# A change to a kernel

A Trainium2 kernel in raw Bass. Each change is traced through the code before it is run; then its result is given, and at the end why.

## The inputs

From the reference program:

~~~python
D_MODEL = 1024
BATCH = 1
SEQ = 256
DEPTH = 2
HG_HEADS = 4
HG_DK = 128
HG_DV = 128
HG_F = HG_HEADS * HG_DK
HG_V = HG_HEADS * HG_DV
HG_CHUNK = 64
SB_HEADS = 8
SB_DH = 64
SB_W = SB_HEADS * SB_DH
SB_BLOCK = 128
PEER_HEADS = 8
PEER_NKEYS = 128
PEER_N = PEER_NKEYS * PEER_NKEYS
PEER_DKEY = 128
PEER_TOPK = 16
PEER_TOK_BLOCK = 16
DN_ALPHA = (2.0 * DEPTH) ** 0.25
DN_BETA = (8.0 * DEPTH) ** -0.25
LN_EPS = 1e-5
RMS_EPS = 1e-6
IN_SIZES = (HG_F, HG_F, HG_V, HG_V, SB_W, SB_W, SB_W, D_MODEL, D_MODEL)
IN_WIDTH = sum(IN_SIZES)
IN_SPLITS = tuple(int(s) for s in np.cumsum(IN_SIZES)[:-1])
GRID_W = 64
CTX_LEN = 256
N_MIXERS = 2
N_HEADS = 16
N_KV_HEADS = 4
HEAD_DIM = D_MODEL // N_HEADS
GROUP = N_HEADS // N_KV_HEADS
Q_DIM = N_HEADS * HEAD_DIM
KV_DIM = N_KV_HEADS * HEAD_DIM
WINDOW = 128
BLOCK = 128
ROPE_THETA = 10000.0
ROPE_QUARTER = HEAD_DIM // 4
CONV_WIDTH = 3
D_FF = 2816
N_MOD = 9
NEG_INF = -1e30
HALF_STEP = 0.5
_drawn_inputs = setup_inputs
def setup_inputs(seed=0):
    out = dict(first_inputs(seed))
    for name, value in second_inputs(seed + 1).items():
        if name != "x":
            out[name + "_2"] = value
    return out
def setup_inputs(seed=0):
    import zlib
    import numpy as np
    out = dict(_drawn_inputs(seed))
    spreads = {}
    factors = {'b_ada': 4.563, 'lb_logits': 8.0, 'hg_norm_g': 32.316, 'attn_sink_2': 8.0}
    for name, (base, spread) in spreads.items():
        noise = np.random.default_rng([zlib.crc32(name.encode()), seed]).standard_normal(out[name].shape)
        drawn = base * np.exp(spread * noise) if base else spread * noise
        out[name] = jnp.asarray(drawn.astype(out[name].dtype))
    for name, factor in factors.items():
        out[name] = (out[name] * factor).astype(out[name].dtype)
    return out
~~~

## The kernel

This version passes the check below. Parts that the changes do not touch are left out, as marked.

~~~python
import math
from contextlib import ExitStack
import numpy as np
import concourse.bass as bass
from concourse import mybir
F32 = mybir.dt.float32
U32 = mybir.dt.uint32
F32R = mybir.dt.float32r
ALU = mybir.AluOpType
ACT = mybir.ActivationFunctionType
AX_X = mybir.AxisListType.X
P = 128
D = 1024
KC = D // P
SEQ = 256
TT = SEQ // P
# ... lines 17 to 20 left out
HG_HEADS = 4
SB_HEADS = 8
SB_DH = 64
PEER_HEADS = 8
TOPK = 16
# ... lines 26 to 35 left out
QUARTER = 1024
# ... lines 37 to 43 stand in the diff
V_C, V_C2, V_CCTX, V_BADA = 0, 8, 16, 24
V_BMOD = 0
# ... lines 46 to 49 left out
class Signal:
    def __init__(self, sem):
        self.sem = sem
        self.base = 0
    def at(self, k):
        return self.base + k
class Steps:
    def __init__(self, eng, count):
        self.eng, self.count, self.n = eng, count, count.base
    def tick(self, ins):
        ins.then_inc(self.count.sem, 1)
        self.n += 1
        self.count.base = self.n
    def wait(self):
        self.eng.wait_ge(self.count.sem, self.n)
    def link(self, ins):
        self.tick(ins)
        self.wait()
    def loop(self, turns, per_turn, body):
        start = self.n
        with self.eng.Fori(0, turns) as i:
            self.n = start + i * per_turn
            body(i)
        self.n = self.count.base = start + turns * per_turn
# ... lines 74 to 96 left out
    def __init__(self, name, n, chunks, cols, source, split, first, index, last, run, off):
        self.name, self.n, self.each, self.cols, self.last = name, n, chunks, cols, last
        self.source, self.split, self.first, self.index = source, split, first, index
        self.run, self.off = run, off
# ... lines 101 to 111 left out
    def __init__(self, order, landed_before):
        self.order, self.landed_before, self.tiles = order, landed_before, 0
class WeightStream:
    SLOTS = 4
    def __init__(self, raw, hi, lo, whole, landed, hi_made, lo_made, used, whole_used):
        self.raw, self.hi, self.lo, self.whole = raw, hi, lo, whole
        self.landed, self.hi_made, self.lo_made = landed, hi_made, lo_made
        self.used, self.whole_used = used, whole_used
        self.groups = []
        self.now = 0
        self.order = []
        self.held_by = []
        self.latest = [None] * self.SLOTS
        self.issued = 0
    def add(self, name, n, chunks, cols, source, split=True, last=None, deep=False):
        first = len(self.order)
# ... lines 128 to 152 left out
    def group(self, after=0):
        at = self.now + after
# ... lines 155 to 171 left out
        at = g.starts(t, 2 * half)
        cols = slice((c0 - at) * g.cols, (c1 - at) * g.cols)
# ... lines 174 to 178 left out
        slot, _ = g.place(t, j, turn)
# ... lines 180 to 228 left out
        before = self.groups[self.groups.index(g) - 1]
# ... lines 230 to 241 left out
        g, t, slot, _ = tile
# ... lines 243 to 268 left out
        first, step = cols.start // 512, cols.step // 512
# ... lines 270 to 280 left out
        unit, at = 2 * t + c0 // 4, c0 % 4
# ... lines 282 to 287 left out
def _build(nc, ctx, a, out):
    def sb(name, shape, dt=F32):
        return ctx.enter_context(nc.sbuf_tensor(name, shape, dt))
    def signal(name):
        return Signal(ctx.enter_context(nc.semaphore(name)))
# ... lines 293 to 299 left out
    y_tok = sb("y_tok", [P, TT, D])
# ... lines 301 to 303 left out
    columns_in = sb("columns", [P, COLUMNS])
    vcol = columns_in[:, 0:4 * P].rearrange("p (g n) -> p g n", g=4)
# ... lines 306 to 315 stand in the diff
    scol = sb("scol", [P, KC])
    bcol = sb("bcol", [P, KC])
# ... lines 318 to 321 left out
    rows = sb("rows", [P, 3, D])
    context_kT = sb("context_kT", [P, 4, SEQ])
    context_v = sb("context_v", [P, TT, NKV * HD])
    ps = ctx.enter_context(nc.psum_tensor("ps", [P, 4, 1024], F32))
    arena, parts, side, first_home = None, None, None, None
# ... lines 327 to 329 left out
    def begin_parts(name, size, dt=F32R, side_size=0):
        nonlocal parts, side, first_home
        inner.close()
        side, first_home = None, None
        if side_size:
            side = inner.enter_context(nc.sbuf_tensor(f"side_{name}", [P, side_size], F32))
# ... lines 336 to 338 left out
        if size:
            parts = inner.enter_context(nc.sbuf_tensor(f"parts_{name}", [P, size], dt))
    def begin_stretch(name, arena_size, parts_size, side_size=0):
        nonlocal arena
        inner.close()
        outer.close()
        arena = outer.enter_context(nc.sbuf_tensor(f"arena_{name}", [P, arena_size], F32))
        begin_parts(name, parts_size, F32R, side_size)
    def carve(*shapes, of=None):
        whole = arena if of is None else of
        at, out_ = 0, []
# ... lines 350 to 364 left out
    unit_free = [signal(f"unit_free_{u}") for u in range(2)]
    vec_step = signal("vec_step")
# ... lines 367 to 370 left out
    late_loaded = signal("late_loaded")
    stored = signal("stored")
    pe_done = signal("pe_done")
    vec_ready = signal("vec_ready")
    act_ready = signal("act_ready")
# ... lines 376 to 380 left out
    cols_ready = signal("cols_ready")
# ... lines 382 to 388 left out
    sb_scored = signal("stick_scores_made")
# ... lines 390 to 396 stand in the diff
    keys_copied = signal("keys_copied")
# ... lines 398 to 451 left out
    weights = WeightStream(raw, w_hi, w_lo, w_whole, halves_landed, hi_made, lo_made, used, whole_used)
# ... lines 453 to 489 left out
        at = MOD_BESIDE * l
# ... lines 491 to 509 left out
    with nc.Block(no_gpsimd_drain=True) as block:
# ... lines 511 to 517 left out
        def _(act):
            act.wait_ge(columns_loaded.sem, 16)
            act.wait_ge(vec_ready.sem, vec_ready.at(1))
# ... lines 521 to 523 left out
        @block.vector
# ... lines 525 to 530 stand in the diff
            v.link(dve.tensor_tensor(lbcol[:, 1, 0, :], vcol[:, 3, V_LB:V_LB + 4],
                                     vcol[:, 3, V_LB + 4:V_LB + 8], ALU.subtract))
            for u in range(2):
                dve.memset(stat[:, u:u + 1], 0.0).then_inc(unit_free[u].sem, 1)
# ... lines 535 to 583 left out
    def project_features(pe, t, bank, x_parts, j=None, turn=None, arrive=None, chunk_arrives=None):
# ... lines 585 to 637 left out
    def project_tokens(pe, t, place, x_parts, arrive=None, chunk_arrives=None):
# ... lines 639 to 679 left out
    def strip_products(pe, unit, start, part, chunks, columns=cond, opens=True):
        for c in range(chunks):
            k = start + c
            at = STRIP * (k % STRIPS)
            mm = pe.matmul(ps[at:at + STRIP, unit, 0:512], columns[:, k, :], part[:, c, :],
                           start=opens and k < STRIPS, stop=k >= KC - STRIPS,
                           skip_group_check=True)
        return mm
    def ada_modulation(l):
        n = ADA_FIRST
        dst, bias = adacol[:, l, :], vcol[:, 0, V_BADA + 48 * l:V_BADA + 48 * (l + 1)]
# ... lines 691 to 693 left out
        with nc.Block(no_gpsimd_drain=True) as block:
# ... lines 695 to 701 stand in the diff
            @block.tensor
# ... lines 703 to 751 left out
    def first_features(scale, shift, full):
        def register(block):
# ... lines 754 to 767 left out
            def _(dve):
# ... lines 769 to 771 left out
                for pair in range(KC // 2):
# ... lines 773 to 775 left out
                    dve.tensor_tensor(hT_lo[:, at, :], full[:, at, :], hT_hi[:, at, :].bitcast(F32),
                                      ALU.subtract).then_inc(pair_split.sem, 1)
# ... lines 778 to 789 left out
    def piece_of(chunk):
        return next(n for n, at in enumerate(PIECES) if chunk < at.stop)
# ... lines 792 to 798 stand in the diff
        with nc.Block(no_gpsimd_drain=True) as block:
            fetching(block, experts, heads)
            @block.tensor
            def _(pe):
                for t in range(TT):
# ... lines 804 to 807 left out
                    mm.then_inc(pe_done.sem, 1)
            @block.scalar
            def _(act):
                s_ = Steps(act, act_step)
# ... lines 812 to 827 left out
            def _(dve):
                dve.scalar_tensor_tensor(out=scol[:], in0=scale, scalar=1.0, in1=gain,
                                         op0=ALU.add, op1=ALU.mult).then_inc(cols_ready.sem, 1)
# ... lines 831 to 833 left out
                dve.reciprocal(stat[:, 4:6], stat[:, 2:4]).then_inc(vec_ready.sem, 1)
# ... lines 835 to 841 left out
    def broadcast_row(pe, column, unit):
        for c in range(KC):
# ... lines 844 to 854 stand in the diff
                sp.wait_ge(pair_split.sem, pair_split.base)
            beside.load_first(sp, w("w_ada", l))
# ... lines 857 to 870 left out
        def _(act):
            for t in range(n):
                split_ahead(act=act, tile=(t, t % 2, t // 2))
                if t == 1:
                    product_wait(act, t)
                    act.activation(sg.rearrange("p h t -> p (h t)"), ps[:, t % 2, :], ACT.Sigmoid)
                    act.activation(km.rearrange("p h t -> p (h t)"), ps[:, t % 2, :],
                                   ACT.Sigmoid, scale=-1.0).then_inc(unit_free[t % 2].sem, 1)
# ... lines 879 to 883 left out
                elif t == 5:
# ... lines 885 to 890 stand in the diff
                unit_wait(dve, 1, 1)
# ... lines 892 to 894 left out
                for h in range(HG_HEADS):
# ... lines 896 to 909 stand in the diff
                    scale_gates()
                if t == 4:
                    dve.wait_ge(forget_logged.sem, forget_logged.at(1))
# ... lines 913 to 926 stand in the diff
                    dve.tensor_copy(dst, ps[:, t % 2, :]).then_inc(unit_free[t % 2].sem, 1)
# ... lines 928 to 932 left out
# ... lines 933 to 947 stand in the diff
                    at = slice(64 * n, 64 * n + 64)
# ... lines 949 to 965 stand in the diff
            if g:
                pe.wait_ge(sb_kept.sem, sb_kept.at(g))
            for n in range(2):
                h = 2 * g + n
                dst = self.summed[64 * n:64 * n + 64, :]
                pe.matmul(dst, self.vb[:, 0, h * 64:(h + 1) * 64], self.S[:, n, 0:SEQ],
                          start=True, stop=False, skip_group_check=True)
# ... lines 973 to 998 stand in the diff
            v.link(dve.tensor_copy(hi, self.summed))
# ... lines 1000 to 1012 stand in the diff
            act.activation(g, ps[:, (t + 1) % 2, :], ACT.Sigmoid).then_inc(unit_free[(t + 1) % 2].sem, 1)
# ... lines 1014 to 1019 stand in the diff
                beside.feed(sp)
            @block.tensor
            def _(pe):
                issued = [0]
# ... lines 1024 to 1060 stand in the diff
                        b = h * TT + t
                        dst = ps[:, 1, t * 512 + h * P:t * 512 + (h + 1) * P]
                        mm = pe.matmul(dst, scores[:, b * P:(b + 1) * P], ia[:, t, h * P:(h + 1) * P],
                                       start=True, stop=(t == 0))
                        if t == 1:
# ... lines 1066 to 1072 stand in the diff
                    for h in range(HG_HEADS):
# ... lines 1074 to 1076 left out
                    mm.then_inc(pe_done.sem, 1)
                if pair == 3:
                    pe.wait_ge(sb_kept.sem, sb_kept.at(stick.GROUPS))
                    beside.turn_rows(pe)
# ... lines 1081 to 1097 stand in the diff
            @block.vector
            def _(dve):
# ... lines 1100 to 1153 stand in the diff
                dve.wait_ge(outputs_kept.sem, outputs_kept.at(1))
# ... lines 1155 to 1157 left out
                dve.tensor_scalar(stat[:, 0:8], stat[:, 0:8], 1.0 / P, RMS_EPS, ALU.mult, ALU.add) \
                   .then_inc(vec_ready.sem, 1)
                v.link(dve.tensor_tensor(o_flat, o_flat, ga.rearrange("p t n -> p (t n)"), ALU.mult))
                dve.wait_ge(act_ready.sem, act_ready.at(2 + NL))
                v.link(dve.reciprocal(stat[:, 16:24], stat[:, 8:16]))
                o_heads = o_flat.rearrange("p (b e) -> p b e", e=P)
# ... lines 1164 to 1170 stand in the diff
                        gain = vcol[:, 3, V_HGG + 4 * l + h:V_HGG + 4 * l + h + 1]
                        src = ps[:, 0, h * SEQ:(h + 1) * SEQ]
# ... lines 1173 to 1179 left out
                    if part == 0:
                        v.wait()
# ... lines 1182 to 1306 left out
        for signal_ in (merged, merged_rounded, merged_split):
# ... lines 1308 to 1423 left out
        for signal_ in (pair_turned, pair_modulated, pair_split):
# ... lines 1425 to 1430 left out
        first = at + (2 * l + k) * KC
# ... lines 1432 to 1502 left out
        def __init__(self, conditions, targets):
            self.conditions, self.targets = conditions, targets
            self.tiles = sum(n for n, _, _, _ in targets)
            self.wide = side[:, 0:2 * STRIP * KC].rearrange("p (c n) -> p c n", c=KC)
            self.row = side[:, 2 * STRIP * KC:2 * STRIP * KC + 512]
            self.turned = ps[:, 3, 512 + SEQ:512 + SEQ + 4 * STRIP].rearrange("p (b n) -> p b n", n=STRIP)
            assert self.tiles * conditions <= STRIP
        def spread(self, dve, v):
            v.link(dve.memset(self.wide, 0.0))
            v.tick(dve.tensor_copy(self.wide[:, :, self.HOME:self.HOME + self.conditions],
                                   cond[:, :, 0:self.conditions]))
# ... lines 1514 to 1516 left out
        def halves(self, pe, first, last):
            for n in range(first, min(last, 2 * self.tiles)):
                tile, half = n // 2, n % 2
                at = self.HOME - self.conditions * tile
                columns = self.wide[:, :, at:at + STRIP]
                if tile == 0:
                    if half == 0:
                        pe.wait_ge(first_beside.sem, first_beside.at(16))
                    start = half * KC // 2
                    strip_products(pe, 3, start, self.first_tile[:, start:start + KC // 2, :], KC // 2,
                                   columns, True)
                    continue
                t = tile - 1
                if half == 0:
                    self.sections = weights.sections(pe, t, t % 2, t // 2)
                start, chunks, (part,) = next(self.sections)
                mm = strip_products(pe, 3, start, part, chunks, columns, False)
                weights.section_done(mm)
# ... lines 1535 to 1616 left out
        tiles, mod_tensor, mod_scalar = modulation_programs(
            l, rows[:, 0, :].rearrange("k (u n) -> k u n", u=2))
# ... lines 1619 to 1737 left out
        def __init__(self, l, hf_tok, index, gate, grow, acts, small):
            self.hf_tok, self.index, self.gate, self.grow, self.acts = hf_tok, index, gate, grow, acts
            self.y = hf_tok
            self.tile = ps[:, EXPERT_UNIT, :]
            self.own_last = l > 0
            self.last_tile = ps[:, EXPERT_UNIT + 1, :] if self.own_last else self.tile
            self.tables = [a[name].rearrange("l n d -> (l n) d") for name in ("peer_u", "peer_v")]
            self.cell = small[:, 32:48]
            self.done, self.fetched = 0, 0
            self.helped = HEADS // 2 if l else HEADS - 6
            self.cells = small[:, 48:80].rearrange("p (s k) -> p s k", s=2)
            self.diagonals = parts[:, 0:2 * SHARED * P].rearrange("p (s r n) -> p s r n", s=2, r=SHARED)
# ... lines 1750 to 1796 left out
        def use(self, dve, head, first, last, turn=0):
# ... lines 1798 to 1889 left out
    def fetching(block, experts, heads, rows_ahead=0):
# ... lines 1891 to 1894 left out
    def renew(dve, v, t):
        v.link(dve.tensor_tensor(x_tok[:, t, :], y_tok[:, t, :], rows[:, 1, :], ALU.mult))
        v.link(dve.tensor_tensor(x_tok[:, t, :], x_tok[:, t, :], rows[:, 2, :], ALU.add))
    def close_layer(block, l, experts):
        last = l == DEPTH - 1
        first, heads = experts.done, HEADS - experts.done
# ... lines 1901 to 2401 left out
        sums = stat[:, 32:40].rearrange("p (t g) -> p t g", g=4)[:, :, 0:parts_y]
# ... lines 2403 to 2412 left out
        cols = slice(g * width, (g + 1) * width)
# ... lines 2414 to 2548 left out
    def token_out(block, name, h, ready=None):
# ... lines 2550 to 2627 left out
        at = V_NG + (l * 6 + k) * KC
# ... lines 2629 to 2637 left out
    def ffn(block, name, parts_y, l, k, gain, closing=None):
# ... lines 2639 to 2659 left out
        at = V_CW + k * KC + c
# ... lines 2661 to 2743 left out
        arrive, row_kept = entry(block)
# ... lines 2745 to 2833 left out
        for signal_ in (conv_tapped, conv_mixed, conv_rounded):
# ... lines 2835 to 2855 left out
    def rotate(dve, v, t, heads, out_, src, cos, sin, tmp, halves=(0, 1)):
# ... lines 2857 to 2942 left out
        arrive, row_kept = entry(block)
# ... lines 2944 to 2997 left out
        for signal_ in (heads_rotated, heads_turned, heads_copied):
# ... lines 2999 to 3002 left out
    def window_attention(block, qkT, rot, rotate_late, kzT, vx, vz, s, pT, band, sink, less_sink):
# ... lines 3004 to 3039 left out
            def values(k):
                i, t = divmod(k, 2)
                pe.wait_ge(copied.sem, copied.at(2 * k + 2))
                if k in (8, 12):
                    pe.wait_ge(cols_ready.sem, cols_ready.at(k // 4 - 1))
                if k == 4:
                    pe.wait_ge(heads_copied.sem, heads_copied.at(TT))
                kv = i // 2
                at = i % 4 * SEQ + t * P
                for c in range(4):
                    v = (vx if c < 2 else vz)[:, c % 2, kv * HD:(kv + 1) * HD]
                    for e in range(2):
                        mm = pe.matmul(ps[64 * e:64 * e + 64, 3, at:at + P], v, pT[:, k % 2, e, c, :],
                                       start=(c == 0), stop=(c == 3), skip_group_check=True)
                mm.then_inc(summed.sem, 1)
# ... lines 3055 to 3153 left out
        for signal_ in (scored, peaked, expd, sink_expd, summed):
            signal_.base += STAGES
        queries_scaled.base += 1
        for signal_ in (heads_rotated, heads_turned, heads_copied):
            signal_.base += TT
        cols_ready.base += KC // 2
        def ready(pe, pair):
            pe.wait_ge(cols_ready.sem, features + pair + 1)
        return ready
    ada_modulation(0)
    for l in range(DEPTH):
# ... lines 3165 to 3171 stand in the diff
            oa_hi, oa_lo, ob_hi, ob_lo = carve((4, SEQ), (4, SEQ), (4, SEQ), (4, SEQ), of=parts)
# ... lines 3173 to 3179 stand in the diff
            if l == 0:
                beside = SideModulation(1, [own, (ADA_FIRST, 0, adacol[:, 1, 0:at].unsqueeze(2),
                                                  vcol[:, 0, V_BADA + 48:V_BADA + 48 + at])])
            else:
# ... lines 3184 to 3200 stand in the diff
        pqT = rest[:, 0:2048].rearrange("p (h t) -> p h t", h=PEER_HEADS)
        keys = rest[:, 2048:3072].rearrange("p (h t) -> p h t", h=PEER_HEADS)
# ... lines 3203 to 3239 left out
    scores, qk, rot, vx, qkT, cos, sin, tmp, band, sink, less_sink, pT = carve(
# ... lines 3241 to 3248 left out
        finish(block, left)
# ... lines 3250 to 3257 stand in the diff
    ang = np.stack([(tok // grid_w).astype(np.float32)[:, None] * freq,
# ... lines 3259 to 3262 left out
    keys = tok.reshape(TT, P)[::-1]
# ... lines 3264 to 3272 stand in the diff
    }
# ... lines 3274 to 3292 left out
    rows = np.zeros((4, P, P), np.float32)
    def put(g, at, name, part=slice(None)):
# ... lines 3295 to 3313 left out
        np.tile(np.arange(TOPK, dtype=np.float32), (P, 1)),
# ... lines 3315 to 3333 left out
~~~

## The check

Each version is built for the chip and then run in the instruction-level simulator with its race detector on. The run must end, and the outputs must be finite and agree with the reference within bounds. A version can fail by a data race, a semaphore race, a deadlock, NaN or inf, wrong values, a read of memory that it has not written, or a refusal by the build. The simulator fills memory that was never written with NaN and refuses most reads of bytes that still belong to an earlier tile.

## Change 1, to the kernel above

~~~diff
--- before.py
+++ after.py
@@ -37,7 +37,8 @@
 ADA_FIRST = 4
 BESIDE_MIXERS = (12, 10)
 MOD_BESIDE = 2
-LEVELS = (64, 32, 16, 8, 4, 2, 1)
+LEVELS = (16, 8, 4, 2, 1, 64, 32)
+FINE = 5
 STRIP = 32
 CANDS = TOPK + (TOPK - 1) * 8
 STRIPS = P // STRIP
@@ -306,10 +307,14 @@
     ident = columns_in[:, 4 * P:5 * P]
     iota16 = columns_in[:, 5 * P:5 * P + TOPK]
     strip_sum = columns_in[:, 5 * P + TOPK:COLUMNS]
-    tri = sb("tri", [P, P])
+    less_tri = sb("less_tri", [P, P])
     before_neg = sb("before_neg", [P, P])
+    less_ones = sb("less_ones", [P, P])
+    mask_parts = sb("mask_parts", [P, 2, P], F32R)
     ones = sb("ones", [P, P])
-    level_mask = sb("level_mask", [P, len(LEVELS) + 1, P], U32)
+    level_mask = sb("level_mask", [P, P + (FINE + 1) * STRIP], U32)
+    coarse_mask = level_mask[:, 0:P]
+    fine_mask = level_mask[:, P:].rearrange("p (n q) -> p n q", q=STRIP)
     cond = sb("cond", [P, KC, STRIP])
     adacol = sb("adacol", [P, DEPTH, 48])
     modcol = sb("modcol", [P, DEPTH, 72, 2])
@@ -390,7 +395,6 @@
     sb_logged = signal("stick_logs_made")
     sb_lost = signal("stick_losses_made")
     sb_summed = signal("stick_losses_summed")
-    sb_left = signal("stick_rest_made")
     sb_weighed = signal("stick_weights_made")
     sb_valued = signal("stick_values_summed")
     sb_kept = signal("stick_values_kept")
@@ -525,6 +529,7 @@
         def _(dve):
             v = Steps(dve, vec_step)
             v.tick(dve.memset(ones[:], 1.0))
+            v.tick(dve.memset(less_ones[:], -1.0))
             dve.memset(cond[:], 0.0).then_inc(vec_ready.sem, 1)
             dve.wait_ge(columns_loaded.sem, 16)
             v.tick(dve.memset(lbcol[:, 0, 0, :], 0.0))
@@ -695,7 +700,8 @@
             @block.sync
             def _(sp):
                 weights.feed(sp)
-                for dst, src in ((tri, "k_tri"), (before_neg, "k_before_neg"), (level_mask, "k_levels")):
+                for dst, src in ((less_tri, "k_less_tri"), (before_neg, "k_before_neg"),
+                                 (level_mask, "k_levels")):
                     sp.dma_start(dst[:], a[src]).then_inc(late_loaded.sem, 16)
                 sp.dma_start(z_tok[:], a["ctx_2"][0].rearrange("(t p) d -> p t d", p=P)) \
                   .then_inc(late_loaded.sem, 16)
@@ -792,7 +798,7 @@
     def keep_busy(pe, n, to=None):
         to = ps[:, 0, 0:256] if to is None else to
         for _ in range(n):
-            pe.matmul(to, ident[:], level_mask[:, 0:2, :].rearrange("p g n -> p (g n)").bitcast(F32),
+            pe.matmul(to, ident[:], level_mask[:, 0:2 * P].bitcast(F32),
                       start=True, stop=True)
     def context_norm(scale, shift, gain, full, experts, heads):
         normed = y_tok
@@ -844,11 +850,12 @@
             mm = pe.matmul(ps[:, unit, c * P:(c + 1) * P], column(c).to_broadcast([P, P]), ident[:],
                            start=True, stop=True)
         return mm
-    def input_projection(block, l, qa, sg, km, ia, ga, qb, kb, vb, B, cleared, beside, arrive):
+    def input_projection(block, l, qa, sg, km, ia, ga, qb, kb, vb, B, E, cleared, beside, arrive):
         weights.begin(f"in{l}")
-        flat = {4: qa, 2: qb, 3: kb}
+        flat = {4: qa, 3: kb}
         tokens = {0: ia, 6: vb}
         n = 7
+        assert math.frexp(SB_DH)[0] == 0.5 and math.frexp(SB_DH)[1] % 2
         @block.sync
         def _(sp):
             if l:
@@ -885,6 +892,8 @@
                     product_wait(act, t)
                     act.activation(ga.rearrange("p t n -> p (t n)"), ps[:, t % 2, :],
                                    ACT.Sigmoid).then_inc(act_ready.sem, 1)
+            act.wait_ge(cols_ready.sem, cols_ready.at(1))
+            act.activation(E, E, ACT.Exp).then_inc(act_ready.sem, 1)
         @block.vector
         def _(dve):
             def scale_gates():
@@ -896,14 +905,16 @@
                     ins = dve.tensor_scalar(sg[:, h, :], sg[:, h, :], lbcol[:, l, 1, h:h + 1],
                                             lbcol[:, l, 0, h:h + 1], ALU.mult, ALU.add)
                 ins.then_inc(forget_scaled.sem, 1)
+            v = Steps(dve, vec_step)
             if l:
-                renew(dve, Steps(dve, vec_step), 1)
+                renew(dve, v, 1)
             for t in range(n):
                 split_ahead(dve=dve, tile=(t, t % 2, t // 2))
+                if t < 2:
+                    for ap in cleared[3 * t:3 * t + 3]:
+                        dve.memset(ap, 0.0)
                 if t == 0:
-                    for ap in cleared:
-                        dve.memset(ap, 0.0)
-                    beside.spread(dve, Steps(dve, vec_step))
+                    beside.spread(dve, v)
                 if t == 1:
                     continue
                 if t == 2:
@@ -913,14 +924,25 @@
                     for h in range(HG_HEADS):
                         for m in range(TT):
                             b = h * TT + m
-                            dve.tensor_tensor_scan(
+                            v.tick(dve.tensor_tensor_scan(
                                 B[:, b * P:(b + 1) * P], ones[:], sg[:, h, m * P:(m + 1) * P], 0.0,
-                                ALU.mult, ALU.add)
+                                ALU.mult, ALU.add))
+                if t == 5 and l == 0:
+                    dve.wait_ge(late_loaded.sem, 16 * 4)
+                    dve.tensor_copy(mask_parts[:, 0, :], ident)
+                    dve.tensor_copy(mask_parts[:, 1, :], before_neg[:])
+                if t == 5:
+                    v.wait()
+                    level_gaps(dve, v, B, E, 0)
                 product_wait(dve, t)
                 if t == 5:
                     dve.wait_ge(act_ready.sem, act_ready.at(1))
                     g = ga.rearrange("p t n -> p (t n)")
                     dve.tensor_tensor(g, ps[:, t % 2, :], g, ALU.mult) \
+                       .then_inc(unit_free[t % 2].sem, 1)
+                elif t == 2:
+                    dve.tensor_scalar(qb.rearrange("p h t -> p (h t)"), ps[:, t % 2, :],
+                                      1.0 / math.sqrt(SB_DH), None, ALU.mult) \
                        .then_inc(unit_free[t % 2].sem, 1)
                 else:
                     dst = flat.get(t, tokens.get(t)).rearrange("p h t -> p (h t)")
@@ -933,15 +955,15 @@
     class StickBreaking:
         GROUPS = SB_HEADS // 2
         WIDTH = SEQ + P
-        def __init__(self, qb, kb, vb, obT, Y, L, S):
+        def __init__(self, qb, kb, vb, obT, L, S):
             self.qb, self.kb, self.vb, self.obT = qb, kb, vb, obT
-            self.Y, self.L, self.S = Y, L, S
+            self.L, self.S = L, S
             self.bank = [ps[:, 2, n * 512:n * 512 + self.WIDTH] for n in range(2)]
             self.banks = ps[:, 2, :].rearrange("p (h n) -> p h n", h=2)[:, :, 0:self.WIDTH]
             self.summed = ps[:, 3, 512:512 + SEQ]
         def scores(self, pe, g):
             if g:
-                pe.wait_ge(sb_left.sem, sb_left.at(g))
+                pe.wait_ge(sb_weighed.sem, sb_weighed.at(g))
             for keys, queries, cols in ((slice(0, P), slice(0, SEQ), slice(0, SEQ)),
                                         (slice(P, SEQ), slice(P, SEQ), slice(SEQ, self.WIDTH))):
                 for n in range(2):
@@ -949,17 +971,19 @@
                     pe.matmul(self.bank[n][:, cols], self.kb[at, g, keys], self.qb[at, g, queries],
                               start=cols.start == 0, stop=False, skip_group_check=True)
             for n in range(2):
-                for cols in (slice(0, P), slice(SEQ, self.WIDTH)):
-                    mm = pe.matmul(self.bank[n][:, cols], ident[:], before_neg[:],
-                                   start=False, stop=True, skip_group_check=True)
+                edges = self.bank[n].rearrange("p (k s) -> p k s", s=P)[:, 0:3:2, :]
+                mm = pe.matmul(edges, mask_parts[:, 0, :], mask_parts[:, 1, :].unsqueeze(1).to_broadcast([P, 2, P]), start=False, stop=False, skip_group_check=True)
             mm.then_inc(sb_scored.sem, 1)
         def sums(self, pe, g):
             pe.wait_ge(sb_lost.sem, sb_lost.at(g + 1))
             for n in range(2):
                 u, L = self.bank[n], self.L
-                pe.matmul(u[:, 0:SEQ], tri[:], L[:, n, 0:SEQ], start=True, stop=False)
-                pe.matmul(u[:, P:SEQ], ones[:], L[:, n, SEQ:], start=False, stop=True)
-                mm = pe.matmul(u[:, SEQ:], tri[:], L[:, n, SEQ:], start=True, stop=True)
+                pe.matmul(u[:, 0:SEQ], less_tri[:], L[:, n, 0:SEQ],
+                          start=False, stop=False, skip_group_check=True)
+                pe.matmul(u[:, P:SEQ], less_ones[:], L[:, n, SEQ:],
+                          start=False, stop=True, skip_group_check=True)
+                mm = pe.matmul(u[:, SEQ:], less_tri[:], L[:, n, SEQ:],
+                               start=False, stop=True, skip_group_check=True)
             mm.then_inc(sb_summed.sem, 1)
         def values(self, pe, g):
             pe.wait_ge(sb_weighed.sem, sb_weighed.at(g + 1))
@@ -973,26 +997,19 @@
                 mm = pe.matmul(dst[:, P:SEQ], self.vb[:, 1, h * 64:(h + 1) * 64], self.S[:, n, SEQ:],
                                start=False, stop=True, skip_group_check=True)
             mm.then_inc(sb_valued.sem, 1)
-        def sizes(self, act, s_, g):
-            scale = 1.0 / math.sqrt(SB_DH)
+        def logs(self, act, s_, g):
             act.wait_ge(sb_scored.sem, sb_scored.at(g + 1))
-            act.activation(self.Y, self.banks, ACT.Copy, scale=scale)
-            s_.tick(act.activation(self.L, self.banks, ACT.Abs, scale=scale))
-        def logs(self, act, s_):
-            s_.wait()
+            s_.link(act.activation(self.L, self.banks, ACT.Abs))
             s_.link(act.activation(self.L, self.L, ACT.Exp, scale=-1.0))
             act.activation(self.L, self.L, ACT.Ln, bias=1.0).then_inc(sb_logged.sem, 1)
         def weights(self, act, g):
-            act.wait_ge(sb_left.sem, sb_left.at(g + 1))
-            act.activation(self.S, self.S, ACT.Exp).then_inc(sb_weighed.sem, 1)
-        def losses(self, dve, v, g):
+            act.wait_ge(sb_summed.sem, sb_summed.at(g + 1))
+            act.activation(self.S, self.banks, ACT.Exp).then_inc(sb_weighed.sem, 1)
+        def losses(self, dve, g):
             L = self.L
             dve.wait_ge(sb_logged.sem, sb_logged.at(g + 1))
-            dve.scalar_tensor_tensor(out=L, in0=self.Y, scalar=0.0, in1=L,
+            dve.scalar_tensor_tensor(out=L, in0=self.banks, scalar=0.0, in1=L,
                                      op0=ALU.max, op1=ALU.add).then_inc(sb_lost.sem, 1)
-        def rest(self, dve, v, g):
-            dve.wait_ge(sb_summed.sem, sb_summed.at(g + 1))
-            dve.tensor_tensor(self.S, self.Y, self.banks, ALU.subtract).then_inc(sb_left.sem, 1)
         def keep(self, dve, v, g):
             dve.wait_ge(sb_valued.sem, sb_valued.at(g + 1))
             hi, lo = [o[:, g, :] for o in self.obT]
@@ -1000,13 +1017,22 @@
             dve.tensor_tensor(lo, self.summed, hi.bitcast(F32), ALU.subtract) \
                .then_inc(sb_kept.sem, 1)
         def end(self):
-            for signal_ in (sb_scored, sb_logged, sb_lost, sb_summed, sb_left, sb_weighed, sb_valued,
-                            sb_kept):
+            for signal_ in (sb_scored, sb_logged, sb_lost, sb_summed, sb_weighed, sb_valued, sb_kept):
                 signal_.base += self.GROUPS
-    BESIDE_VALUES = ((2, 3, 3, 3), (2, 3, 3, 3))
-    BESIDE_LEVELS = ((2, 1, 2, 1, 2, 1, 2, 2), (2, 1, 1, 1, 1, 0, 1, 2))
+    BESIDE_VALUES = ((2, 3, 3, 3), (2, 2, 3, 3))
+    BESIDE_LEVELS = ((2, 1, 2, 1, 2, 1, 2, 2), (2, 1, 1, 1, 1, 1, 1, 2))
+    def halves(ap, m):
+        r = ap.rearrange("p (b two m) -> p b two m", two=2, m=m)
+        return r[:, :, 0, :], r[:, :, 1, :]
+    def level_gaps(dve, v, B, E, n):
+        m = LEVELS[n]
+        b_lo, b_hi = halves(B, m)
+        e_lo, e_hi = halves(E, m)
+        mid = b_lo[:, :, m - 1:m].to_broadcast([P, 1024 // (2 * m), m])
+        v.link(dve.tensor_tensor(e_hi, b_hi, mid, ALU.subtract))
+        dve.tensor_tensor(e_lo, mid, b_lo, ALU.subtract).then_inc(cols_ready.sem, 1)
     def mixers(l, qa, sg, km, ia, ga, oaT, tmp, beside, stick, gates):
-        B, E, qe, ke, scores, cross, o, sq = tmp
+        B, E, qe, ke, scores, fine, cross, o, sq = tmp
         blocks = HG_HEADS * TT
         def keep_gate(act, t):
             g = gates[:, t * 4:(t + 1) * 4, :].rearrange("p b t -> p (b t)")
@@ -1014,6 +1040,8 @@
         NL = len(LEVELS)
         assert sum(BESIDE_VALUES[l]) + sum(BESIDE_LEVELS[l]) == 2 * beside.tiles
         ahead = weights.first_tile(weights.named(f"gates{l}"))
+        def fine_place(n):
+            return ps[:, 1, n % 2 * 512:n % 2 * 512 + SEQ]
         with nc.Block(no_gpsimd_drain=True) as block:
             @block.sync
             def _(sp):
@@ -1024,37 +1052,47 @@
                 def fill(n):
                     beside.halves(pe, issued[0], issued[0] + n)
                     issued[0] += n
-                def stick_step(n):
-                    g = n // 2
-                    if n % 2:
-                        stick.sums(pe, g)
-                        return
+                def fine_blocks(place, keys, queries):
+                    for b in range(blocks):
+                        for first in range(0, P, STRIP):
+                            cols = slice(b * P + first, b * P + first + STRIP)
+                            mm = pe.matmul(place[first:first + STRIP, b * STRIP:(b + 1) * STRIP],
+                                           keys[:, cols], queries[:, cols],
+                                           start=True, stop=True, skip_group_check=True)
+                    mm.then_inc(pe_done.sem, 1)
+                def coarse_blocks(m, keys, queries):
+                    for b in range(blocks):
+                        for first in range(0, P, 2 * m):
+                            lower = slice(b * P + first, b * P + first + m)
+                            upper = slice(b * P + first + m, b * P + first + 2 * m)
+                            mm = pe.matmul(ps[first:first + m, 0, upper], keys[:, lower],
+                                           queries[:, upper], start=True, stop=True,
+                                           skip_group_check=True)
+                    mm.then_inc(pe_done.sem, 1)
+                def level(n):
+                    pe.wait_ge(vec_ready.sem, vec_ready.at(1 + n))
+                    if n < FINE:
+                        fine_blocks(fine_place(n + 1), ke[n % 2], qe[n % 2])
+                    elif n < NL:
+                        coarse_blocks(LEVELS[n], ke[n % 2], qe[n % 2])
+                    else:
+                        for h in range(HG_HEADS):
+                            mm = pe.matmul(ps[:, 1, 512 + h * P:512 + (h + 1) * P],
+                                           ke[n % 2][:, 2 * h * P:(2 * h + 1) * P],
+                                           qe[n % 2][:, (2 * h + 1) * P:(2 * h + 2) * P],
+                                           start=True, stop=True)
+                        mm.then_inc(pe_done.sem, 1)
+                fine_blocks(fine_place(0), km.rearrange("p h t -> p (h t)"), qa.rearrange("p h t -> p (h t)"))
+                for g in range(stick.GROUPS):
                     stick.scores(pe, g)
                     if g:
                         stick.values(pe, g - 1)
                     fill(BESIDE_VALUES[l][g])
-                for h in range(HG_HEADS):
-                    for t in range(TT):
-                        b = h * TT + t
-                        mm = pe.matmul(ps[:, 0, b * P:(b + 1) * P], km[:, h, t * P:(t + 1) * P],
-                                       qa[:, h, t * P:(t + 1) * P], start=True, stop=True)
-                mm.then_inc(pe_done.sem, 1)
-                for n in range(NL):
-                    stick_step(n)
-                    pe.wait_ge(vec_ready.sem, vec_ready.at(1 + n))
-                    for b in range(blocks):
-                        mm = pe.matmul(ps[:, (n + 1) % 2, b * P:(b + 1) * P],
-                                       ke[:, b * P:(b + 1) * P], qe[:, b * P:(b + 1) * P],
-                                       start=True, stop=True)
-                    mm.then_inc(pe_done.sem, 1)
-                    fill(BESIDE_LEVELS[l][n])
-                stick_step(NL)
-                pe.wait_ge(vec_ready.sem, vec_ready.at(1 + NL))
-                for h in range(HG_HEADS):
-                    mm = pe.matmul(ps[:, 0, h * P:(h + 1) * P], ke[:, 2 * h * P:(2 * h + 1) * P],
-                                   qe[:, (2 * h + 1) * P:(2 * h + 2) * P], start=True, stop=True)
-                mm.then_inc(pe_done.sem, 1)
-                fill(BESIDE_LEVELS[l][NL])
+                    level(2 * g)
+                    fill(BESIDE_LEVELS[l][2 * g])
+                    level(2 * g + 1)
+                    stick.sums(pe, g)
+                    fill(BESIDE_LEVELS[l][2 * g + 1])
                 pe.wait_ge(vec_ready.sem, vec_ready.at(2 + NL))
                 for t in range(TT):
                     for h in range(HG_HEADS):
@@ -1066,7 +1104,7 @@
                             mm = pe.matmul(dst, cross[:, h * P:(h + 1) * P],
                                            ia[:, 0, h * P:(h + 1) * P], start=False, stop=True)
                 mm.then_inc(pe_done.sem, 1)
-                stick.values(pe, NL // 2)
+                stick.values(pe, stick.GROUPS - 1)
             def between(pe, pair):
                 if pair == 2:
                     pe.wait_ge(vec_ready.sem, vec_ready.at(4 + NL))
@@ -1081,17 +1119,22 @@
             @block.scalar
             def _(act):
                 s_ = Steps(act, act_step)
-                for n in range(NL + 1):
-                    if n and n % 2 == 0:
-                        stick.sizes(act, s_, n // 2)
+                def exponentials(n):
                     act.wait_ge(cols_ready.sem, cols_ready.at(1 + n))
-                    act.activation(E[:], E[:], ACT.Exp).then_inc(act_ready.sem, 1)
-                    if n == 0:
-                        stick.sizes(act, s_, 0)
-                    if n % 2 == 0:
-                        stick.logs(act, s_)
-                    else:
-                        stick.weights(act, n // 2)
+                    if n < NL:
+                        act.activation(E[n % 2], E[n % 2], ACT.Exp).then_inc(act_ready.sem, 1)
+                        return
+                    tb, te = [ap.rearrange("p (h t m) -> p h t m", t=TT, m=P) for ap in (B, E[n % 2])]
+                    act.activation(te[:, :, 1, :], tb[:, :, 1, :], ACT.Exp)
+                    act.activation(te[:, :, 0, :], te[:, :, 0, :], ACT.Exp).then_inc(act_ready.sem, 1)
+                exponentials(1)
+                for g in range(stick.GROUPS):
+                    stick.logs(act, s_, g)
+                    if 2 * g + 2 <= NL:
+                        exponentials(2 * g + 2)
+                    stick.weights(act, g)
+                    if 2 * g + 3 <= NL:
+                        exponentials(2 * g + 3)
                 act.wait_ge(vec_ready.sem, vec_ready.at(3 + NL))
                 act.activation(stat[:, 8:16], stat[:, 0:8], ACT.Sqrt).then_inc(act_ready.sem, 1)
                 beside.keep_rows(act)
@@ -1100,54 +1143,57 @@
                 v = Steps(dve, vec_step)
                 q_all = qa.rearrange("p h t -> p (h t)")
                 k_all = km.rearrange("p h t -> p (h t)")
-                def take(n):
+                scores_b = scores.rearrange("p (b t) -> p b t", t=P)
+                fine_b = fine.rearrange("p (b q) -> p b q", q=STRIP)
+                def take_fine(n):
                     dve.wait_ge(pe_done.sem, pe_done.at(n + 1))
-                    mask = level_mask[:, n, :].unsqueeze(1).to_broadcast([P, blocks, P])
                     v.link(dve.copy_predicated(
-                        scores.rearrange("p (b t) -> p b t", t=P), mask,
-                        ps[:, n % 2, :].rearrange("p (b t) -> p b t", t=P)))
-                for n, m in enumerate(LEVELS):
-                    nb = 1024 // (2 * m)
-                    def halves(ap):
-                        r = ap.rearrange("p (b two m) -> p b two m", two=2, m=m)
-                        return r[:, :, 0, :], r[:, :, 1, :]
-                    b_lo, b_hi = halves(B)
-                    e_lo, e_hi = halves(E)
-                    mid = b_lo[:, :, m - 1:m].to_broadcast([P, nb, m])
-                    v.tick(dve.tensor_tensor(e_hi, b_hi, mid, ALU.subtract))
-                    v.wait()
-                    dve.tensor_tensor(e_lo, mid, b_lo, ALU.subtract).then_inc(cols_ready.sem, 1)
+                        fine_b, fine_mask[:, n, :].unsqueeze(1).to_broadcast([P, blocks, STRIP]),
+                        fine_place(n).rearrange("p (b q) -> p b q", q=STRIP)))
+                def gaps(n):
+                    if n < NL:
+                        level_gaps(dve, v, B, E[n % 2], n)
+                    elif n == NL:
+                        tb, te = [ap.rearrange("p (h t m) -> p h t m", t=TT, m=P) for ap in (B, E[n % 2])]
+                        dve.tensor_tensor(te[:, :, 0, :],
+                                          tb[:, :, 0, P - 1:P].to_broadcast([P, HG_HEADS, P]),
+                                          tb[:, :, 0, :], ALU.subtract).then_inc(cols_ready.sem, 1)
+                def scaled(n):
+                    dve.wait_ge(act_ready.sem, act_ready.at(1 + n))
+                    if n >= 2:
+                        dve.wait_ge(pe_done.sem, pe_done.at(n))
+                    if n < NL:
+                        tiles = [halves(ap, LEVELS[n]) for ap in (E[n % 2], qe[n % 2], ke[n % 2], q_all, k_all)]
+                    else:
+                        tiles = [ap.rearrange("p (h t m) -> p h t m", t=TT, m=P)
+                                 for ap in (E[n % 2], qe[n % 2], ke[n % 2], q_all, k_all)]
+                        tiles = [(ap[:, :, 0, :], ap[:, :, 1, :]) for ap in tiles]
+                    (e_lo, e_hi), (_, q_hi), (k_lo, _), (_, qa_hi), (ka_lo, _) = tiles
+                    v.link(dve.tensor_tensor(q_hi, qa_hi, e_hi, ALU.mult))
+                    dve.tensor_tensor(k_lo, ka_lo, e_lo, ALU.mult).then_inc(vec_ready.sem, 1)
+                gaps(1)
+                for n in range(NL + 1):
+                    scaled(n)
                     if n % 2:
-                        stick.losses(dve, v, n // 2)
-                    if n >= 1:
-                        take(n - 1)
+                        stick.losses(dve, n // 2)
+                    if n + 2 <= NL:
+                        dve.wait_ge(vec_ready.sem, vec_ready.at(1 + n))
+                        gaps(n + 2)
+                    if 1 <= n <= FINE + 1:
+                        take_fine(n - 1)
                     if n and n % 2 == 0:
                         stick.keep(dve, v, n // 2 - 1)
-                    dve.wait_ge(act_ready.sem, act_ready.at(1 + n))
-                    if n >= 1:
-                        dve.wait_ge(pe_done.sem, pe_done.at(n + 1))
-                    v.link(dve.tensor_tensor(halves(qe)[1], halves(q_all)[1], e_hi, ALU.mult))
-                    dve.tensor_tensor(halves(ke)[0], halves(k_all)[0], e_lo, ALU.mult) \
-                       .then_inc(vec_ready.sem, 1)
-                    dve.wait_ge(vec_ready.sem, vec_ready.at(1 + n))
-                    if n % 2:
-                        stick.rest(dve, v, n // 2)
-                tiles = [ap.rearrange("p (h t m) -> p h t m", t=TT, m=P) for ap in (B, E, qe, ke, q_all, k_all)]
-                tb, te, tq, tk, tqa, tka = tiles
-                v.link(dve.tensor_copy(te[:, :, 1, :], tb[:, :, 1, :]))
-                dve.tensor_tensor(te[:, :, 0, :], tb[:, :, 0, P - 1:P].to_broadcast([P, HG_HEADS, P]),
-                                  tb[:, :, 0, :], ALU.subtract).then_inc(cols_ready.sem, 1)
-                stick.losses(dve, v, NL // 2)
-                take(NL - 1)
-                dve.wait_ge(act_ready.sem, act_ready.at(1 + NL))
+                    if n == FINE + 1:
+                        for j in range(STRIPS):
+                            strip = slice(j * STRIP, (j + 1) * STRIP)
+                            v.tick(dve.tensor_copy(scores_b[strip, :, strip], fine_b[strip]))
+                        v.wait()
                 dve.wait_ge(pe_done.sem, pe_done.at(NL + 1))
-                v.link(dve.tensor_tensor(tq[:, :, 1, :], tqa[:, :, 1, :], te[:, :, 1, :], ALU.mult))
-                dve.tensor_tensor(tk[:, :, 0, :], tka[:, :, 0, :], te[:, :, 0, :], ALU.mult) \
-                   .then_inc(vec_ready.sem, 1)
-                take(NL)
-                stick.rest(dve, v, NL // 2)
+                v.link(dve.copy_predicated(
+                    scores_b, coarse_mask.unsqueeze(1).to_broadcast([P, blocks, P]),
+                    ps[:, 0, :].rearrange("p (b t) -> p b t", t=P)))
                 dve.wait_ge(pe_done.sem, pe_done.at(NL + 2))
-                dve.tensor_copy(cross[:], ps[:, 0, 0:512]).then_inc(vec_ready.sem, 1)
+                dve.tensor_copy(cross[:], ps[:, 1, 512:1024]).then_inc(vec_ready.sem, 1)
                 dve.wait_ge(pe_done.sem, pe_done.at(NL + 3))
                 o_flat = o.rearrange("p t n -> p (t n)")
                 dve.tensor_copy(o_flat, ps[:, 1, :]).then_inc(outputs_kept.sem, 1)
@@ -1164,7 +1210,7 @@
                 dve.tensor_tensor(o_heads, o_heads,
                                   stat[:, 16:24].unsqueeze(2).to_broadcast([P, 8, P]), ALU.mult) \
                    .then_inc(vec_ready.sem, 1)
-                stick.keep(dve, v, NL // 2)
+                stick.keep(dve, v, stick.GROUPS - 1)
                 dve.wait_ge(pe_done.sem, pe_done.at(4 + NL))
                 for part in range(2):
                     for h in range(HG_HEADS):
@@ -3165,7 +3211,7 @@
         with nc.Block(no_gpsimd_drain=True) as block:
             if l:
                 arrive = close_layer(block, l - 1, experts)
-            begin_stretch(f"layer{l}", 11264, 4096, 1024)
+            begin_stretch(f"layer{l}", 11264, 4096, 1024 + 2 * D)
             (qa, sg, km, ia, ga, qb, kb, vb, work) = carve(
                 (4, SEQ), (4, SEQ), (4, SEQ), (TT, 512), (TT, 512), (4, SEQ), (4, SEQ), (TT, 512),
                 (3072,))
@@ -3173,7 +3219,9 @@
             if not l:
                 arrive = first_features(adacol[:, l, 8:16], lambda c: adacol[:, l, c:c + 1],
                                         arena[:, 0:2048].rearrange("p (c t) -> p c t", t=SEQ))(block)
-            ke, scores, cross = work[:, 0:1024], work[:, 1024:2048], work[:, 2048:2560]
+            scores, cross, fine = work[:, 1024:2048], work[:, 2048:2560], work[:, 2560:2816]
+            E = (rows[:, 1, :], sg.rearrange("p h t -> p (h t)"))
+            qe, ke = (rows[:, 2, :], side[:, 1024:1024 + D]), (work[:, 0:1024], side[:, 1024 + D:1024 + 2 * D])
             at = 4 * ADA_FIRST
             own = (12 - ADA_FIRST, 0, adacol[:, l, at:48].unsqueeze(2),
                    vcol[:, 0, V_BADA + 48 * l + at:V_BADA + 48 * (l + 1)])
@@ -3184,17 +3232,16 @@
                 beside = SideModulation(3, [own, (MOD_BESIDE, 1, modcol[:, 1, 0:4 * MOD_BESIDE],
                                                   vcol[:, 2, V_BMOD:V_BMOD + 4 * MOD_BESIDE])])
             assert beside.tiles == BESIDE_MIXERS[l]
-            input_projection(block, l, qa, sg, km, ia, ga, qb, kb, vb, rows[:, 0, :], (rows[:, 2, :], ke, scores),
-                             beside, arrive)
+            input_projection(block, l, qa, sg, km, ia, ga, qb, kb, vb, rows[:, 0, :], E[0],
+                             (qe[0], ke[0], scores, qe[1], ke[1], fine), beside, arrive)
         oaT, obT = (oa_hi, oa_lo), (ob_hi, ob_lo)
         _, gates = carve((4096,), (2 * KC, SEQ))
         o = y_tok[:, 0, :].rearrange("p (t n) -> p t n", t=TT)
         weights.turn_to(f"beside{l}")
-        Y, L, S = [ap[:, 0:2 * StickBreaking.WIDTH].rearrange("p (n w) -> p n w", n=2)
-                   for ap in (sg.rearrange("p h t -> p (h t)"), y_tok[:, 0, :], y_tok[:, 1, :])]
+        L, S = [y_tok[:, k, 0:2 * StickBreaking.WIDTH].rearrange("p (n w) -> p n w", n=2) for k in range(2)]
         mixers(l, qa, sg, km, ia, ga, oaT,
-               (rows[:, 0, :], rows[:, 1, :], rows[:, 2, :], ke, scores, cross, o, rows[:, 1, :]),
-               beside, StickBreaking(qb, kb, vb, obT, Y, L, S), gates)
+               (rows[:, 0, :], E, qe, ke, scores, fine, cross, o, rows[:, 1, :]),
+               beside, StickBreaking(qb, kb, vb, obT, L, S), gates)
         hf_tok, index, gate, small, rest = carve((TT, D), (TT, PEER_HEADS, TOPK),
                                                  (TT, PEER_HEADS, TOPK), (128,), (8576,))
         index = index.bitcast(U32)
@@ -3250,8 +3297,10 @@
 def constants():
     i = np.arange(P)
     s, t = i[:, None], i[None, :]
-    levels = [s == t] + [(s // (2 * m) == t // (2 * m)) & (s % (2 * m) < m) & (t % (2 * m) >= m)
-                         for m in LEVELS]
+    level = lambda m, t: (s // (2 * m) == t // (2 * m)) & (s % (2 * m) < m) & (t % (2 * m) >= m)
+    q = np.arange(STRIP)[None, :] + s // STRIP * STRIP
+    levels = [np.logical_or.reduce([level(m, t) for m in LEVELS[FINE:]]), s == q] \
+        + [level(m, q) for m in LEVELS[:FINE]]
     tok = np.arange(SEQ)
     grid_w, quarter = 64, HD // 4
     freq = (np.float32(10000.0) ** (-np.arange(quarter, dtype=np.float32) / np.float32(quarter)))
@@ -3264,9 +3313,9 @@
     band = np.where(np.abs(keys[None, :, :] - q[:, :, None]) <= 128, 0.0, NEG).astype(np.float32)
     f = np.float32
     return {
-        "k_tri": (s >= t).astype(f),
+        "k_less_tri": -(s >= t).astype(f),
         "k_before_neg": np.where(s < t, 0.0, NEG).astype(f),
-        "k_levels": np.ascontiguousarray(np.stack(levels, 1).astype(np.uint32)),
+        "k_levels": np.ascontiguousarray(np.concatenate(levels, 1).astype(np.uint32)),
         "k_cos": table(np.cos),
         "k_sin": table(np.sin),
         "k_band": band,
~~~

### Trace

1. The diff, hunk by hunk.
   - `LEVELS` is reordered to (16, 8, 4, 2, 1, 64, 32) and `FINE = 5` is added.
   - New `less_tri`, `less_ones`, `mask_parts`. `level_mask` becomes 128 + 6·32 = 320 columns.
   - `sb_left` is removed and `less_ones` is set to -1. The loads and `keep_busy` follow the new names.
   - `input_projection` scales `qb`, ticks the scans into `B`, fills `mask_parts`, and makes the first gaps and first Exp in `E`.
   - `StickBreaking` accumulates the negative sums onto the scores in `ps[:, 2]`. `Y` and `rest` go.
   - `mixers` on TensorE: fine levels go to alternating halves of `ps[:, 1]`, coarse levels to `ps[:, 0]`, the cross product to `ps[:, 1, 512:1024]`.
   - `mixers` on ScalarE and VectorE: `E`, `qe` and `ke` become pairs, and `take_fine` replaces `take`.
   - The side buffer grows by 2048 floats. `constants` follows.

2. Masks. `levels` concatenates 128 coarse columns, 32 columns of `s == q`, and five times 32. That is 320, the width of the tile. Fine index 0 is the diagonal and index n is `LEVELS[n - 1]`. The first five levels have 2m ≤ 32, so each fits one strip. The coarse mask covers partitions 0–63 × columns 64–127, 0–31 × 32–63 and 64–95 × 96–127. `coarse_blocks` writes exactly those places. `keep_busy` reads 256 of the 320 columns. This closes.

3. Handover from `input_projection`. The eight scans tick `v`, and `v.wait()` precedes `level_gaps(..., 0)`. Inside it, `e_hi` is linked before `e_lo` increments `cols_ready`, and ScalarE waits `cols_ready.at(1)`. The gap work precedes the t = 5 product wait and depends on nothing ScalarE does later, so no cycle appears. The `act_ready` base update is left out. With the old single increment retained as the base step, the extra Exp is `at(1)` in `mixers`, the value that `scaled(0)` waits for. The `late_loaded` wait of 64 matches the four loads printed; the lines after them are left out.

4. Stick breaking. `SB_DH` = 64 gives frexp (0.5, 7), so the assertion holds and the scale is exactly 0.125. `edges` selects column groups 0 and 2 of three, with shape [P, 2, P], matching the broadcast operand. Scores start with `start` only at column 0, and the second write lands on cleared bits. The sums then use `start=False` and add. The Trainium skill's PSUM page describes that add-or-overwrite behaviour. With `less_tri` and `less_ones` negative, the bank holds score minus losses.

5. Can these PSUM reads meet a write? ScalarE reads after `sb_scored`. VectorE reads after `sb_logged`. TensorE adds after `sb_lost`. ScalarE reads again after `sb_summed`, and the next scores wait `sb_weighed.at(g)`. The chain is complete in both banks of `ps[:, 2]`.

6. Operand pairs. `scaled(n)` for n ≥ 2 waits `pe_done.at(n)`. The initial fine product gives 1 and `level(k)` gives k + 2, so n means `level(n - 2)` has finished with `qe[n % 2]` and `ke[n % 2]`. `gaps(n + 2)` overwrites `E[n % 2]` after `vec_ready.at(1 + n)`, when both multiplies have finished. In `exponentials(7)` the upper half comes from `B` directly. These pairs close.

7. Fine PSUM places. `fine_place(n)` is `ps[:, 1, n % 2 * 512 : ... + SEQ]`: even n in the first bank of unit 1, odd n in the second. TensorE's initial product writes place 0. `level(0)` writes place 1, and `level(1)` writes `fine_place(2)`, the same bytes as place 0. Who guarantees that VectorE has taken place 0 before `level(1)` writes?

8. First trips on VectorE. Turn 0: `scaled(0)` raises `vec_ready` to 1, then `gaps(2)`; no take, since `1 <= n` fails. Turn 1: `scaled(1)` ends with `.then_inc(vec_ready.sem, 1)`, value 2. Next come `stick.losses(dve, 0)`, a wait and `gaps(3)`, and only then `take_fine(0)`, which reads place 0. TensorE's `level(1)` begins with `pe.wait_ge(vec_ready.sem, vec_ready.at(1 + n))`, value 2. That wait is met before `take_fine(0)` is issued.

9. Does another TensorE wait cover it? Before `level(1)` in group 0 stand `stick.scores(pe, 0)`, which has no wait at g = 0, `fill(...)`, `level(0)` with `vec_ready` 1, and another `fill`. The printed waits of `fill` concern weights. `sb_lost` is waited only in `stick.sums`, after `level(1)`, and is raised before `take_fine(0)` anyway. `take_fine(0)` itself waits `pe_done.at(1)`, which says place 0 was written and does not hold back its overwriting. Nothing orders the read before the write.

10. Middle and last trips. Turn 3: `scaled(3)` raises 4, `level(3)` writes `fine_place(4)` in the even bank, and `take_fine(2)` reads the even bank later. Turn 4: `level(4)` writes `fine_place(5)` against `take_fine(3)`, both in the odd bank. Turns 5 and 6: `level(5)` and `level(6)` write `ps[:, 0]`, so those are clear. Turn 7: the cross product writes the odd bank after `scaled(7)`, while `take_fine(5)` at turn 6 was linked earlier; that closes. The overlap exists at turns 1 to 4. The removed loop had `take(n - 1)` before the multiply that raised `vec_ready`, which is the order these places need.

11. Consequence. TensorE writes and VectorE reads the same addresses of one bank with no ordering. The Trainium skill's PSUM page says such simultaneous accesses by two engines are a collision, and that matmuls must be guarded by semaphore per bank and quadrant. If the write lands first, the diagonal is taken from level 8's product and the values are wrong too.

12. Space. `side` adds 8192 bytes per partition, `less_ones` 512 and `mask_parts` 1024, while `level_mask` gives back 2816. Net is +6912 bytes; the total cannot be formed from the printed lines. `side[:, 0:1024]` still holds exactly `wide` (512) and `row` (512), so the new `qe[1]` and `ke[1]` do not touch it.

13. Ranking. The unordered pair `level(n)` against `take_fine(n - 1)` for n = 1 to 4 follows from printed lines on every schedule, and is met first in layer 0 at n = 1. Wrong values would be only its consequence. A space refusal remains possible but unsupported. The forecast is a data race on `ps[:, 1, 0:256]`.

Verdict before the run: it fails with a data race (chance of passing: 4 in 100).

### Result

The version failed with a data race.

~~~text
PsumBankConflict: PSUM bank conflict (core 0): DVE READ(ps) and the earlier PE WRITE(ps) both use PSUM bank 2, partitions 0-31, and nothing orders them: the earlier instruction is PE instruction #707 and engine DVE is only synchronized with PE instructions through #630.
Prior Instruction I-1298 :  PE Matmult out=[dt.float32@ps_set+1248:[[4096, 32], [1, 32]]] in=[dt.float32@side_layer0_set+1920:[[3072, 128], [1, 32]], dt.float32@side_layer0_set+2944:[[3072, 128], [1, 32]]] start_tensor_calc=True stop_tensor_calc=True tile_size=(128, 32) tile_position=(0, 0) 
Current Instruction I-1694 : DVE CopyPredicated wait:S[pe_done]>=2 out=[dt.float32@arena_layer0_set+10752:[[11264, 128], [1, 256]]] in=[dt.uint32@level_mask_set+128:[[320, 128], [0, 8], [1, 32]], dt.float32@ps_set+1024:[[4096, 128], [1, 256]]]  update:S[vec_step]++1
~~~

## Trying a fix

Steps 7 to 10 found this. The PE write at `ps_set+1248` (1024 + 7·32) is the last block of `level(1)`, reading `qe[1]` and `ke[1]`; the DVE read of `ps_set+1024` is `take_fine(0)`. Each take must finish before `scaled(n)` raises `vec_ready`.

~~~diff
--- before.py
+++ after.py
@@ -1174,4 +1174,6 @@
                 gaps(1)
                 for n in range(NL + 1):
+                    if 1 <= n <= FINE + 1:
+                        take_fine(n - 1)
                     scaled(n)
                     if n % 2:
@@ -1180,6 +1182,4 @@
                         dve.wait_ge(vec_ready.sem, vec_ready.at(1 + n))
                         gaps(n + 2)
-                    if 1 <= n <= FINE + 1:
-                        take_fine(n - 1)
                     if n and n % 2 == 0:
                         stick.keep(dve, v, n // 2 - 1)
~~~

`take_fine(n - 1)` is linked, so its read is over before `scaled(n)` releases `level(n)`, which reuses that bank, for n = 1 to 4. Its wait `pe_done.at(n)` is one that `scaled(n)` already makes from n = 2, and at n = 1 it names the initial product, so no cycle arises. Counts and space stay. The remaining risk is a later fault in left-out lines or in values, which the first stop hid. Chance of passing: 83 in 100.

The patched version passed the check.

The run confirms that moving the take closes the fault and that no second fault that the check sees stood behind it; the patched version was not run on a chip. The patch cures the fault. "Each take must finish before `scaled(n)` raises `vec_ready`" is too strong: at turns 5 and 6 `level(n)` writes `ps[:, 0]`, so that order is extra. Given up is the overlap of `take_fine(n - 1)` with `level(n)`; it may still overlap `level(n - 1)`, which writes the other bank or, from n = 6, `ps[:, 0]`. A third bank in the rotation of `fine_place` could be another mend, if one is free at those turns.

## Why change 1 failed

The deciding rule is that two engines using one PSUM bank × quadrant need an order; it comes from the message and from the Trainium skill's PSUM page. Before the change, `take(n - 1)` stood ahead of the multiply that raised `vec_ready`. By that page an overlap on a chip raises an error and corrupts reads; an early overwrite also gives wrong scores. The chip outcome is not run.

The trace in hindsight. The forecast was right. Steps 7 to 9 decided it, naming the exact pair in the message. Step 10 also correctly names the old protection and the extent of the overlap, n = 1 to 4. Recounted, the net growth is 6912 bytes. Step 3 rested on left-out base updates for `act_ready`. The patched version leaves that code and the buffer sizes unchanged, so its pass settles the doubts about `act_ready` and space for the build and simulator only.

To carry over. When a consumer's PSUM read is moved behind the increment that releases the producer's next product, count how many products can be outstanding at that increment and check that the rotation has that many banks; if it has fewer, the read has to be ordered before the write that reuses its bank, by finishing before that increment or by a further wait of the producer. Here two places served three overlapping uses.
